# A change to a kernel

A Trainium2 kernel in Tile. Each change is traced through the code before it is run; then its result is given, and at the end why.

## The inputs

From the reference program:

~~~python
D_MODEL = 2048
BATCH = 1
SEQ = 256
DEPTH = 2
CHUNK = 64
Q_BLOCK = 128
EPS = 1e-6
N_BRANCH = 3
BRANCH_WIDTH = D_MODEL // 2
A_NOPE = 128
A_ROPE = 64
A_V = 128
A_HEADS = BRANCH_WIDTH // A_V
A_Q_RANK = D_MODEL // 4
A_KV_RANK = D_MODEL // 8
A_ROPE_THETA = 10000.0
B_DK = 64
B_DV = 128
B_HEADS = BRANCH_WIDTH // B_DV
B_ROT = B_DK // 4
B_ROPE_THETA = 500000.0
C_DH = 128
C_HEADS = BRANCH_WIDTH // C_DH
C_LEFT_CHUNKS = 8
C_BAND = (C_LEFT_CHUNKS + 1) * CHUNK
C_REL_MAX = 128
C_N_REL = (CHUNK - 1) + C_REL_MAX + 1
IN_SPLITS = (A_Q_RANK, A_KV_RANK, A_ROPE, BRANCH_WIDTH,
             B_HEADS * 2 * B_DK, B_HEADS * 2 * B_DK, B_HEADS * B_DV, BRANCH_WIDTH,
             C_HEADS * C_DH, C_HEADS * C_DH, C_HEADS * C_DH, BRANCH_WIDTH,
             N_BRANCH * D_MODEL)
D_IN = sum(IN_SPLITS)
SPLIT_POINTS = tuple(int(v) for v in np.cumsum(IN_SPLITS)[:-1])
kernel_name = "hybrid_mla_diff_chunkband_block"
_drawn_inputs = setup_inputs
def setup_inputs(seed: int = 0) -> dict:
    key = jax.random.key(seed)
    ks = jax.random.split(key, 18)
    def nrm(k, shape, scale):
        return jax.random.normal(k, shape, jnp.float32) * scale
    def gain(k, shape):
        return 1.0 + 0.02 * jax.random.normal(k, shape, jnp.float32)
    return {
        "x": nrm(ks[0], (BATCH, SEQ, D_MODEL), 1.0),
        "g_pre": gain(ks[1], (DEPTH, D_MODEL)),
        "w_in": nrm(ks[2], (DEPTH, D_MODEL, D_IN), D_MODEL ** -0.5),
        "a_g_cq": gain(ks[3], (DEPTH, A_Q_RANK)),
        "a_g_ckv": gain(ks[4], (DEPTH, A_KV_RANK)),
        "a_w_uq": nrm(ks[5], (DEPTH, A_Q_RANK, A_HEADS * (A_NOPE + A_ROPE)), A_Q_RANK ** -0.5),
        "a_w_ukv": nrm(ks[6], (DEPTH, A_KV_RANK, A_HEADS * (A_NOPE + A_V)), A_KV_RANK ** -0.5),
        "a_g_q": gain(ks[7], (DEPTH, A_NOPE + A_ROPE)),
        "a_g_k": gain(ks[8], (DEPTH, A_NOPE + A_ROPE)),
        "b_g_q": gain(ks[9], (DEPTH, B_DK)),
        "b_g_k": gain(ks[10], (DEPTH, B_DK)),
        "b_lam": nrm(ks[11], (DEPTH, 4, B_DK), 0.1),
        "b_g_sub": gain(ks[12], (DEPTH, B_DV)),
        "c_g_q": gain(ks[13], (DEPTH, C_DH)),
        "c_g_k": gain(ks[14], (DEPTH, C_DH)),
        "c_rel_bias": nrm(ks[15], (DEPTH, C_HEADS, C_N_REL), 0.2),
        "w_branch": nrm(ks[16], (DEPTH, N_BRANCH, BRANCH_WIDTH, D_MODEL), BRANCH_WIDTH ** -0.5),
        "w_out": nrm(ks[17], (DEPTH, D_MODEL, D_MODEL), D_MODEL ** -0.5),
    }
def setup_inputs(seed=0):
    import zlib
    import numpy as np
    out = dict(_drawn_inputs(seed))
    spreads = {}
    factors = {'g_pre': 3.761,
     'a_g_cq': 8.0,
     'a_g_ckv': 8.0,
     'a_g_q': 8.0,
     'a_g_k': 8.0,
     'b_g_q': 7.198,
     'b_g_k': 6.957,
     'b_g_sub': 8.0,
     'c_g_q': 8.0,
     'c_g_k': 8.0,
     'c_rel_bias': 4.613}
    for name, (base, spread) in spreads.items():
        noise = np.random.default_rng([zlib.crc32(name.encode()), seed]).standard_normal(out[name].shape)
        drawn = base * np.exp(spread * noise) if base else spread * noise
        out[name] = jnp.asarray(drawn.astype(out[name].dtype))
    for name, factor in factors.items():
        out[name] = (out[name] * factor).astype(out[name].dtype)
    return out
~~~

## The kernel

This version passes the check below. Parts that the changes do not touch are left out, as marked.

~~~python
import math
from contextlib import ExitStack
import concourse.bass as bass
import concourse.tile as tile
from concourse import mybir
from concourse._compat import with_exitstack
F32 = mybir.dt.float32
F32R = mybir.dt.float32r
AF = mybir.ActivationFunctionType
ALU = mybir.AluOpType
AX = mybir.AxisListType
P = 128
DEPTH = 2
SEQ = 256
DM = 2048
NT = SEQ // P
KT = DM // P
BW = 1024
HH = 4
EPS = 1e-6
BIG = 1e30
CHUNK = 64
A_SCALE = (128 + 64) ** -0.5
B_SCALE = 64 ** -0.5
C_SCALE = 128 ** -0.5
G_PRE, G_CQ, G_CKV = 0, 16, 20
G_AQ, G_AK, G_BQ, G_BK, G_BSUB, G_CQH, G_CKH = 22, 23, 24, 25, 26, 27, 28
NCOL = 29
T_AQC, T_AQS, T_AKC, T_AKS = 0, 64, 128, 192
T_BQC, T_BQS, T_BKC, T_BKS = 256, 272, 288, 304
NTAB = 320
NROW = NTAB + 256
NB = 383
def stream_plan():
    order = []
    for l in range(DEPTH):
        def win(name, lo, n):
            order.append(("w_in", l, lo, DM, n))
        win("cq", 0, 512)
        win("ckv", 512, 320)
        win("az", 832, 512)
        win("az", 832 + 512, 512)
        order.append(("uq", l, 0, 512, 512))
        order.append(("uq", l, 1024, 512, 512))
        order.append(("ukv", l, 0, 256, 512))
        order.append(("ukv", l, 1024, 256, 512))
        order.append(("uq", l, 512, 512, 512))
        order.append(("ukv", l, 512, 256, 512))
        order.append(("ukv", l, 1536, 256, 512))
        qb = 1856
        for hf in range(2):
            for s in (1, 0, 2, 3):
                win("b", qb + s * BW + hf * 512, 512)
        gb = 1856 + 8 * BW
        for j in range(4):
            win("g", gb + j * 512, 512)
            order.append(("br0", l, j * 512, BW, 512))
        qc = 1856 + 4 * BW
        for hf in range(2):
            for s in (1, 0, 3, 2):
                win("c", qc + s * BW + hf * 512, 512)
        for n in (1, 2):
            for j in range(4):
                win("g", gb + n * DM + j * 512, 512)
                order.append((f"br{n}", l, j * 512, BW, 512))
        for j in range(4):
# ... lines 67 to 69 left out
def trunk_kernel(ctx: ExitStack, tc: tile.TileContext, x, xT, w, cols, rows, tab, bias, ident_d, out):
    nc = tc.nc
    const = ctx.enter_context(tc.tile_pool(name="const", bufs=1))
    lay = ctx.enter_context(tc.tile_pool(name="lay", bufs=1))
    xgp = ctx.enter_context(tc.tile_pool(name="xgp", bufs=1))
    att = ctx.enter_context(tc.tile_pool(name="att", bufs=5))
    zp = ctx.enter_context(tc.tile_pool(name="zp", bufs=4))
    bigp = ctx.enter_context(tc.tile_pool(name="bigp", bufs=1))
    wrp = ctx.enter_context(tc.tile_pool(name="wrp", bufs=4))
    wsp = ctx.enter_context(tc.tile_pool(name="wsp", bufs=3))
    natp = ctx.enter_context(tc.tile_pool(name="natp", bufs=3))
    wk = ctx.enter_context(tc.tile_pool(name="wk", bufs=2))
    sm = ctx.enter_context(tc.tile_pool(name="sm", bufs=3))
    dram = ctx.enter_context(tc.tile_pool(name="dram", bufs=1, space=bass.MemoryType.DRAM))
    ps_m = ctx.enter_context(tc.tile_pool(name="ps_m", bufs=4, space=bass.MemoryType.PSUM))
    ps_s = ctx.enter_context(tc.tile_pool(name="ps_s", bufs=2, space=bass.MemoryType.PSUM))
    ps_t = ctx.enter_context(tc.tile_pool(name="ps_t", bufs=2, space=bass.MemoryType.PSUM))
    def att_tile(name, dt=F32R, shape=(P, 2, HH, SEQ)):
        return att.tile(list(shape), dt, tag="att", name=name)
    wfirst = wrp.tile([P, 2, 512], F32, tag="wr", name="l0cq_r0")
# ... lines 90 to 92 left out
    colt = const.tile([P, DEPTH, NCOL], F32, name="colt")
# ... lines 94 to 97 left out
    ones = const.tile([P, 2], F32, name="ones")
    nc.gpsimd.memset(ones, 1.0)
    nc.scalar.activation(ones[:, 1:2], ones[:, 0:1], AF.Copy)
    ident = const.tile([P, P], F32, name="ident")
    nc.gpsimd.dma_start(ident, ident_d)
    mhalf = const.tile([P, 16], F32, name="mhalf")
    nc.gpsimd.memset(mhalf, -0.5)
    maskt = const.tile([P, SEQ], F32, name="maskt")
    nc.gpsimd.memset(maskt, 0.0)
    nc.gpsimd.memset(maskt[0:CHUNK, P + CHUNK:], BIG)
    cgain = const.tile([P, DEPTH, 8], F32, name="cgain")
    warm = xgp.tile([P, 512], F32R, tag="xl3", name="warm")
    nc.vector.memset(warm.bitcast(F32), 0.0)
    wps = ps_t.tile([P, 512], F32, tag="t", name="wps")
    for i in range(12):
        nc.tensor.matmul(wps, warm[:, :P], warm, start=True, stop=True)
    state = {"off": 0, "n": 0}
    due = []
    away = set()
    def later(n, fn):
        due.append((state["n"] + n, fn))
    def run_due():
        state["n"] += 1
        for x in [x for x in due if x[0] <= state["n"]]:
            due.remove(x)
            x[1]()
    def matunit(lhs, K, N, name, pre=None):
        ps = [ps_m.tile([P, 512], F32, tag="mm", name=f"{name}_p{t}") for t in range(NT)]
        nk = K // P
        for c in range(nk // 2):
            if pre is not None:
                pre(c)
            o = state["off"]
            wr = wrp.tile([P, 2, 512], F32, tag="wr", name=f"{name}_r{c}") if o else wfirst
            state["off"] += 2 * P * N
            src = w[o:o + 2 * P * N].rearrange("(p k n) -> p k n", p=P, k=2)
            wh = wsp.tile([P, 2, 512], F32R, tag="wh", name=f"{name}_h{c}")
            wl = wsp.tile([P, 2, 512], F32R, tag="wl", name=f"{name}_l{c}")
            for ks in ((slice(0, 1), slice(1, 2)) if o == 0 else (slice(0, 2),)):
                if o:
                    state["last"] = nc.sync.dma_start(wr[:, ks, :N], src[:, ks, :])
                state["cast"] = nc.scalar.copy(wh[:, ks, :N], wr[:, ks, :N])
                nc.vector.tensor_tensor(out=wl[:, ks, :N], in0=wr[:, ks, :N], in1=wh[:, ks, :N].bitcast(F32),
                                        op=ALU.subtract)
            run_due()
            for k2 in range(2):
                kt = 2 * c + k2
                h, lo = lhs(kt)
                for t in range(NT):
                    ts = slice(t * P, (t + 1) * P)
                    first, last = kt == 0, kt == nk - 1
                    nc.tensor.matmul(ps[t][:, :N], h[:, ts], wh[:, k2, :N], start=first, stop=False)
                    nc.tensor.matmul(ps[t][:, :N], h[:, ts], wl[:, k2, :N], start=False, stop=False)
                    nc.tensor.matmul(ps[t][:, :N], lo[:, ts], wh[:, k2, :N], start=False, stop=last)
        return ps
    def split(dh, dl, src, gain=None):
        if gain is None:
            nc.scalar.copy(dh, src)
            nc.vector.tensor_tensor(out=dl, in0=src, in1=dh.bitcast(F32), op=ALU.subtract)
        else:
            nc.scalar.activation(dh, src, AF.Copy, scale=gain)
            nc.vector.scalar_tensor_tensor(out=dl, in0=src, scalar=gain, in1=dh.bitcast(F32),
                                           op0=ALU.mult, op1=ALU.subtract)
    def split_stacked(d0, d1, src, gain=None):
        a, b = slice(0, 64), slice(64, P)
        for hi, lo, d in ((a, b, d0), (b, a, d1)):
            if gain is None:
                nc.scalar.copy(d[hi], src[hi])
                nc.vector.tensor_tensor(out=d[lo], in0=src[hi], in1=d[hi].bitcast(F32), op=ALU.subtract)
            else:
                nc.scalar.activation(d[hi], src[hi], AF.Copy, scale=gain[hi])
                nc.vector.scalar_tensor_tensor(out=d[lo], in0=src[hi], scalar=gain[hi],
                                               in1=d[hi].bitcast(F32), op0=ALU.mult, op1=ALU.subtract)
    def split_twice(d0, d1, l0, l1, src):
        a, b = slice(0, 64), slice(64, P)
        for hi, lo, d, dl in ((a, b, d0, l0), (b, a, d1, l1)):
            for o in (hi, lo):
                nc.scalar.copy(d[o], src[hi])
                nc.vector.tensor_tensor(out=dl[o], in0=src[hi], in1=d[hi].bitcast(F32), op=ALU.subtract)
    def to_transposed(src, nblk, dh, dl, gain, name, per_block=False, put=None):
        for b0 in range(0, nblk, 2):
            pt = ps_t.tile([P, 2, SEQ], F32, tag="t", name=f"{name}_t{b0}")
            for b in range(2):
                for t in range(NT):
                    nc.tensor.transpose(out=pt[:, b, t * P:(t + 1) * P],
                                        in_=src(t)[:, (b0 + b) * P:(b0 + b + 1) * P], identity=ident)
            if put is not None:
                put(slice(b0, b0 + 2), pt)
            elif per_block:
                for b in range(2):
                    split(dh[:, b0 + b, :], dl[:, b0 + b, :], pt[:, b, :], gain(b0 + b))
            else:
                split(dh[:, b0:b0 + 2, :], dl[:, b0:b0 + 2, :], pt, gain)
    def nat_pair(name):
        return natp.tile([P, NT, 512], F32, tag="nat", name=name)
    def bounce(src, name, at, then=None, dst=None):
        turned = zp.tile([P, NT, 4, HH, 32], F32, tag="z", name=f"{name}_tu")
        scr = dram.tile([NT, P, 4, 128], F32, name=f"{name}_scr")
        for t in range(NT):
            nc.vector.transpose(turned[:, t].rearrange("p j b c -> p b j c"), src[:, t, :])
        dst = src if dst is None else dst
        flat = dst.rearrange("p t f -> p (t f)")
        away.add(name)
        def write():
            with tc.issue_after(state["last"].ins):
                nc.sync.dma_start(scr.rearrange("t p j f -> p t (j f)"), turned.rearrange("p t j b c -> p t (j b c)"))
        def read():
            sv = scr.rearrange("t (i r) j f -> j r (t i) f", r=32)
            with tc.issue_after(state["last"].ins):
                for j in range(4):
                    nc.sync.dma_start(flat[32 * j:32 * j + 32].rearrange("p (q f) -> p q f", f=128), sv[j])
            if then is None:
                away.remove(name)
        def use():
            with tc.issue_after(state["cast"].ins):
                then(flat)
            away.remove(name)
        later(at[0], write)
        later(at[1], read)
        if then is not None:
            later(at[2], use)
        return flat
    def bounced(z, b=None):
        v = z.rearrange("p (q b c) -> p q b c", b=HH, c=32)
        return v if b is None else v[:, :, b, :]
    def as_bounced(d):
        if len(d.shape) == 2:
            return d.rearrange("p (q c) -> p q c", c=32)
        return d.rearrange("p b (q c) -> p q b c", c=32)
    def from_bounced(z, dh, dl, gain, per_block=False, put=None):
        if per_block:
            for b in range(HH):
                split(as_bounced(dh[:, b, :]), as_bounced(dl[:, b, :]), bounced(z, b), gain(b))
            return
        if gain is not None:
            nc.scalar.activation(z, z, AF.Copy, scale=gain)
        if put is not None:
            put(bounced(z), as_bounced)
        else:
            split(as_bounced(dh), as_bounced(dl), bounced(z))
    def rstd(ss, n, width, name):
        nc.gpsimd.tensor_scalar(out=ss, in0=ss, scalar1=1.0 / width, scalar2=EPS, op0=ALU.mult, op1=ALU.add)
        nc.gpsimd.tensor_tensor(out=ss, in0=ss, in1=mhalf[:, :n], op=ALU.pow)
    def qk_natural(ps, gs, rcol, name):
        ng = 512 // gs
        pair = nat_pair(f"{name}_n")
        nats = [pair[:, t, :] for t in range(NT)]
        for t in range(NT):
            nc.scalar.copy(nats[t], ps[t])
        ss = sm.tile([P, NT, 8], F32, tag="ss", name=f"{name}_ss")
        for t in range(NT):
            sq = wk.tile([P, 512], F32, tag="sq", name=f"{name}_sq{t}")
            if rcol is None:
                nc.scalar.activation(sq, nats[t], AF.Square)
            else:
                nc.scalar.activation(sq, nats[t], AF.Square, scale=rcol[:, t:t + 1])
            nc.vector.tensor_reduce(out=ss[:, t, :ng], in_=sq.rearrange("p (g d) -> p g d", g=ng),
                                    axis=AX.X, op=ALU.add)
        for t in range(NT):
            rstd(ss[:, t, :ng], ng, gs, name)
            if rcol is not None:
                nc.gpsimd.tensor_tensor(out=ss[:, t, :ng], in0=ss[:, t, :ng],
                                        in1=rcol[:, t:t + 1].to_broadcast([P, ng]), op=ALU.mult)
            nc.vector.tensor_tensor(out=nats[t].rearrange("p (g d) -> p g d", g=ng),
                                    in0=nats[t].rearrange("p (g d) -> p g d", g=ng),
                                    in1=ss[:, t, :ng].unsqueeze(2).to_broadcast([P, ng, gs]), op=ALU.mult)
        return pair
    def rope(dst, src, ctab, stab, ng, half, eng, name):
        shp = [P, ng, 2 * half]
        hb = [P, ng, half]
        t1 = wk.tile([P, 512], F32, tag="sq", name=f"{name}_a")
        t2 = wk.tile([P, 512], F32, tag="sq", name=f"{name}_b")
        v1 = t1[:, :ng * 2 * half].rearrange("p (g d) -> p g d", g=ng)
        v2 = t2[:, :ng * 2 * half].rearrange("p (g d) -> p g d", g=ng)
        eng.tensor_tensor(out=v1, in0=src, in1=ctab.unsqueeze(1).to_broadcast(shp), op=ALU.mult)
        eng.tensor_tensor(out=v2[:, :, :half], in0=src[:, :, half:],
                          in1=stab[:, :half].unsqueeze(1).to_broadcast(hb), op=ALU.mult)
        eng.tensor_tensor(out=v2[:, :, half:], in0=src[:, :, :half],
                          in1=stab[:, half:].unsqueeze(1).to_broadcast(hb), op=ALU.mult)
        eng.tensor_tensor(out=dst, in0=v1, in1=v2, op=ALU.add)
    def vsplit(ps, rcol, name):
        v = att_tile(f"{name}_v", shape=(P, 2, NT, 512))
        for t in range(NT):
            split(v[:, 0, t, :], v[:, 1, t, :], ps[t], None if rcol is None else rcol[:, t:t + 1])
        return v
    def silu_gate(ps, rcol, name):
        z = zp.tile([P, NT, 512], F32, tag="z", name=name)
        for t in range(NT):
            nc.scalar.activation(z[:, t, :], ps[t], AF.Silu, scale=rcol[:, t:t + 1])
        return z
    def scores(parts, name):
        s = ps_s.tile([P, 512], F32, tag="s", name=name)
        for i, (a, b, both) in enumerate(parts):
            last = i == len(parts) - 1
            if both:
                nc.tensor.matmul(s[:, 0:SEQ].rearrange("p (m k) -> p m k", m=2), a[:, 0:P], b[:, :, 0:P],
                                 start=i == 0, stop=last)
            else:
                nc.tensor.matmul(s[:, 0:P], a[:, 0:P], b[:, 0, 0:P], start=i == 0, stop=last)
        todo = [(a, b[:, m, :]) for a, b, both in parts for m in range(1 + both)]
        for i, (a, b) in enumerate(todo):
            nc.tensor.matmul(s[:, SEQ:], a[:, P:SEQ], b, start=i == 0, stop=i == len(todo) - 1)
        return s
    def softmax_exp(s, add, mx, sums, name):
        p = wk.tile([P, 384], F32, tag="p", name=name, bufs=3)
        low = wk.tile([P, P], F32, tag="low", name=f"{name}_low")
        nc.vector.tensor_tensor(out=low, in0=s[:, P:SEQ], in1=add(0), op=ALU.add)
        for t in range(NT):
            so = s[:, 0:P] if t == 0 else s[:, SEQ:]
            o = slice(0, P) if t == 0 else slice(P, 384)
            nc.vector.tensor_tensor_reduce(out=so, in0=so, in1=low if t == 0 else add(t), scale=1.0, scalar=3e38,
                                           op0=ALU.add, op1=ALU.min, accum_out=mx[:, t:t + 1])
            nc.scalar.activation(p[:, o], so, AF.Exp, bias=mx[:, t:t + 1], scale=-1.0,
                                 accum_out=sums[:, t:t + 1])
        return p
    def p_transposed(p, name):
        pt = ps_t.tile([P, 512], F32, tag="t", name=f"{name}_pt")
        for b in range(3):
            nc.tensor.transpose(out=pt[:, b * P:(b + 1) * P], in_=p[:, b * P:(b + 1) * P], identity=ident)
        pp = wk.tile([P, 2, 384], F32R, tag="pp", name=f"{name}_pp")
        split(pp[:, 0, :], pp[:, 1, :], pt[:, :384])
        return pp
    def attend(p, v, hl, name):
        pp = p_transposed(p, name)
        o = ps_t.tile([P, NT, 2, P], F32, tag="t", name=f"{name}_o")
# ... lines 323 to 330 left out
        low = wk.tile([P, NT, P], F32, tag="olow", name=f"{name}_low")
# ... lines 332 to 334 left out
    def attend_transposed(p, v, hl, name):
        pp = p_transposed(p, name)
        o = ps_t.tile([P, 512], F32, tag="t", name=f"{name}_o")
# ... lines 338 to 345 left out
        low = wk.tile([P, NT, P], F32, tag="olow", name=f"{name}_low")
        nc.scalar.copy(low[:, 0, :], o[:, SEQ:384])
        nc.vector.tensor_tensor(out=o[:, P:SEQ], in0=o[:, P:SEQ], in1=low[:, 0, :], op=ALU.add)
        return o
    def mask_add(t):
        return maskt[:, P:] if t == 0 else maskt
    def simple_half(z, parts, v, add, name):
        zt = z
        assert f"{name}zT" not in away
        for hl in range(HH):
            n = f"{name}{hl}"
            mx = sm.tile([P, NT], F32, tag="mx", name=f"{n}_mx")
            su = sm.tile([P, NT], F32, tag="su", name=f"{n}_su")
            s = scores(parts(hl), f"{n}_s")
            p = softmax_exp(s, add(hl), mx, su, f"{n}_e")
            nc.vector.reciprocal(su, su)
            for t in range(NT):
                pc = p[:, 0:P] if t == 0 else p[:, P:384]
                nc.scalar.activation(pc, pc, AF.Copy, scale=su[:, t:t + 1])
            o = attend_transposed(p, v, hl, n)
            zc = bounced(zt, hl)
            nc.vector.tensor_tensor(out=zc, in0=as_bounced(o[:, :SEQ]), in1=zc, op=ALU.mult)
        return zt
    def diff_half(z, parts, v, nlam, name):
        for hl in range(HH):
            n = f"{name}{hl}"
            mx = sm.tile([P, 2, NT], F32, tag="mx2", name=f"{n}_mx")
            su = sm.tile([P, 2, NT], F32, tag="su2", name=f"{n}_su")
            rs = sm.tile([P, 2, NT], F32, tag="rs2", name=f"{n}_rs")
            cc = sm.tile([P, NT], F32, tag="cc", name=f"{n}_cc")
            ps = []
            for m in range(2):
                s = scores(parts(hl, m), f"{n}_s{m}")
                ps.append(softmax_exp(s, mask_add, mx[:, m, :], su[:, m, :], f"{n}_e{m}"))
            nc.vector.reciprocal(rs, su)
            nc.vector.scalar_tensor_tensor(out=cc, in0=su[:, 0, :], scalar=nlam, in1=rs[:, 1, :],
                                           op0=ALU.mult, op1=ALU.mult)
            p0, p1 = ps
            for t in range(NT):
                o = slice(0, P) if t == 0 else slice(P, 384)
                nc.vector.scalar_tensor_tensor(out=p0[:, o], in0=p1[:, o], scalar=cc[:, t:t + 1], in1=p0[:, o],
                                               op0=ALU.mult, op1=ALU.add)
            o = attend(p0, v, hl, n)
            ss = sm.tile([P, NT], F32, tag="ssb", name=f"{n}_ss")
            for t in range(NT):
                sq = wk.tile([P, 512], F32, tag="sq", name=f"{n}_sq{t}")
                nc.scalar.activation(sq[:, :P], o[:, t, :], AF.Square, scale=rs[:, 0, t:t + 1],
                                     accum_out=ss[:, t:t + 1])
            rstd(ss, NT, P, n)
            nc.gpsimd.tensor_tensor(out=ss, in0=ss, in1=rs[:, 0, :], op=ALU.mult)
            for t in range(NT):
                zc = z[:, t, hl * P:(hl + 1) * P]
                nc.vector.scalar_tensor_tensor(out=zc, in0=o[:, t, :], scalar=ss[:, t:t + 1], in1=zc,
                                               op0=ALU.mult, op1=ALU.mult)
    xg_next = None
    ssx = None
    x_src = x
    for l in range(DEPTH):
        lam_init = 0.8 - 0.6 * math.exp(-0.3 * l)
        def gcol(i, n=1):
            return colt[:, l, i:i + n]
        def xlhs(kt):
            return xgh[kt // 4][:, kt % 4, :], xgl[kt // 4][:, kt % 4, :]
        if l == 0:
            xgh = [xgp.tile([P, 4, SEQ], F32R, tag=f"xh{c}", name=f"xh0_{c}") for c in range(4)]
            xgl = [xgp.tile([P, 4, SEQ], F32R, tag=f"xl{c}", name=f"xl0_{c}") for c in range(4)]
        else:
            xgh, xgl = xg_next
        def first_split(c):
            if c:
                nc.sync.dma_start(xts[c // 2][:, 2 * (c % 2):2 * (c % 2) + 2, :], xT[:, 2 * c:2 * c + 2, :])
            for kt in (2 * c, 2 * c + 1):
                split(xgh[kt // 4][:, kt % 4, :], xgl[kt // 4][:, kt % 4, :], xts[kt // 4][:, kt % 4, :],
                      gcol(G_PRE + kt))
        def first_load():
            xn = bigp.tile([P, NT, 4, 512], F32, tag="big", name="xn")
            with tc.issue_after(state["last"].ins):
                nc.sync.dma_start(xn, x.rearrange("(t p) (j d) -> p t j d", p=P, j=4))
            return xn
        def first_norm(xn):
            ss = sm.tile([P, NT, 4], F32, tag="ssx", name="ssx0")
            with tc.issue_after(state["cast"].ins):
                for t in range(NT):
                    for j in range(4):
                        nc.scalar.activation(xn[:, t, j, :], xn[:, t, j, :], AF.Square,
                                             accum_out=ss[:, t, j:j + 1])
            return ss
        def norm_early(c):
            nonlocal ssx
            if c == 5:
                ssx = first_norm(xn)
        pcq = matunit(xlhs, DM, 512, f"l{l}cq", first_split if l == 0 else None)
        rcol = lay.tile([P, NT], F32, tag="rcol", name=f"rcol{l}")
# ... lines 439 to 443 left out
        rowt = wk.tile([P, 2, 512], F32, tag="g", name=f"rowt{l}").rearrange("p a b -> p (a b)")
        nc.sync.dma_start(rowt[:, :NROW], rows[l:l + 1, :].to_broadcast([P, NROW]))
        rt = lay.tile([P, NT, NTAB], F32, tag="rt", name=f"rt{l}")
        nc.sync.dma_start(rt, tab)
        nc.vector.tensor_tensor(out=rt, in0=rt, in1=rowt[:, :NTAB].unsqueeze(1).to_broadcast([P, NT, NTAB]),
                                op=ALU.mult)
        lam = lay.tile([P, 4], F32, tag="lam", name=f"lam{l}")
        lv = rowt[:, NTAB:NROW].rearrange("p (a b d) -> p a b d", a=2, b=2)
        lp = rowt[:, NROW:NROW + 128].rearrange("p (a d) -> p a d", a=2)
        nc.vector.tensor_tensor(out=lp, in0=lv[:, :, 0, :], in1=lv[:, :, 1, :], op=ALU.mult)
        nc.vector.tensor_reduce(out=lam[:, 0:2], in_=lp, axis=AX.X, op=ALU.add)
        nc.scalar.activation(lam[:, 0:2], lam[:, 0:2], AF.Exp)
        nc.vector.scalar_tensor_tensor(out=lam[:, 2:3], in0=lam[:, 1:2], scalar=-lam_init, in1=lam[:, 0:1],
                                       op0=ALU.add, op1=ALU.subtract)
        nlam = lam[:, 2:3]
        cg = cgain[:, l, :]
        for i, (g, s) in enumerate(((G_AQ, -A_SCALE), (G_BQ, -B_SCALE), (G_CQH, -C_SCALE),
                                    (G_BSUB, 1.0 - lam_init), (G_BK, 1.0))):
            nc.gpsimd.tensor_scalar(out=cg[:, i:i + 1], in0=gcol(g), scalar1=s, scalar2=0.0,
                                    op0=ALU.mult, op1=ALU.add)
        for i in (1, 4):
            for base in (0, 64):
                nc.gpsimd.memset(cg[base:base + 16, i:i + 1], 1.0)
        def in_unit(name, n=512):
            return matunit(xlhs, DM, n, f"l{l}{name}")
        ss = sm.tile([P, NT], F32, tag="sscq", name=f"sscq{l}")
        ncq = nat_pair(f"ncq{l}")
        for t in range(NT):
            sq = wk.tile([P, 512], F32, tag="sq", name=f"cq_sq{l}{t}")
            nc.scalar.activation(sq, pcq[t], AF.Square, scale=rcol[:, t:t + 1], accum_out=ss[:, t:t + 1])
            rstd(ss[:, t:t + 1], 1, 512, "cq")
            nc.gpsimd.tensor_tensor(out=ss[:, t:t + 1], in0=ss[:, t:t + 1], in1=rcol[:, t:t + 1], op=ALU.mult)
            nc.scalar.activation(ncq[:, t, :], pcq[t], AF.Copy, scale=ss[:, t:t + 1])
        abig = bigp.tile([P, 4, HH, SEQ], F32R, tag="big", name=f"abig{l}")
        cqh, cql = abig[:, 0], abig[:, 1]
        bounce(ncq, f"cqT{l}", (9, 11, 14),
               lambda z: from_bounced(z, cqh, cql, lambda b: gcol(G_CQ + b), per_block=True))
        if l:
            pkv = in_unit("ckv", 320)
        ss = sm.tile([P, NT, 2], F32, tag="sskv", name=f"sskv{l}")
        kvpair = nat_pair(f"nkv{l}")
        nkv = [kvpair[:, t, :] for t in range(NT)]
        for t in range(NT):
            sq = wk.tile([P, 512], F32, tag="sq", name=f"kv_sq{l}{t}")
            nc.scalar.activation(sq[:, :256], pkv[t][:, :256], AF.Square, scale=rcol[:, t:t + 1],
                                 accum_out=ss[:, t, 0:1])
            nc.scalar.activation(sq[:, 256:320], pkv[t][:, 256:320], AF.Square, scale=rcol[:, t:t + 1],
                                 accum_out=ss[:, t, 1:2])
            rstd(ss[:, t, 0:1], 1, 256, "kv")
            rstd(ss[:, t, 1:2], 1, 64, "kr")
            nc.gpsimd.tensor_tensor(out=ss[:, t, :], in0=ss[:, t, :], in1=rcol[:, t:t + 1].to_broadcast([P, 2]),
                                    op=ALU.mult)
            nat = nkv[t]
            nc.scalar.activation(nat[:, :256], pkv[t][:, :256], AF.Copy, scale=ss[:, t, 0:1])
            nc.scalar.activation(nat[:, 256:320], pkv[t][:, 256:320], AF.Copy, scale=ss[:, t, 1:2])
            kr0 = nat[:, 256:320].unsqueeze(1)
            rope(nat[:, 320:384].unsqueeze(1), kr0, rt[:, t, T_AKC:T_AKC + 64], rt[:, t, T_AKS:T_AKS + 64],
                 1, 32, nc.gpsimd, f"kr{l}{t}")
            nc.gpsimd.tensor_copy(nat[:, 256:320], nat[:, 320:384])
        kv = wk.tile([P, 4, SEQ], F32R, tag="g", name=f"ckv{l}")
        krt = lay.tile([P, 2, SEQ], F32R, tag="krt", name=f"krt{l}")
        to_transposed(lambda t: nkv[t], 2, kv[:, 0:2, :], kv[:, 2:4, :], lambda b: gcol(G_CKV + b), f"kvT{l}",
                      per_block=True)
        pt = ps_t.tile([P, 2, SEQ], F32, tag="t", name=f"krT{l}")
        for t in range(NT):
            nc.tensor.transpose(out=pt[:, 0, t * P:(t + 1) * P], in_=nkv[t][:, 256:384], identity=ident)
        split(krt[:, 0, :], krt[:, 1, :], pt[:, 0, :])
        def cqlhs(kt):
            return cqh[:, kt, :], cql[:, kt, :]
        def kvlhs(kt):
            return kv[:, kt, :], kv[:, 2 + kt, :]
        bh = [None, None]
        bl = [None, None]
        def b_split(z, hf, name, gain=None):
            bh[hf] = zp.tile([P, HH, SEQ], F32R, tag=f"bh{hf}", name=f"{name}h", bufs=1)
            bl[hf] = zp.tile([P, HH, SEQ], F32R, tag=f"bl{hf}", name=f"{name}l", bufs=1)
            assert not [x for x in away if x.startswith(name)]
            from_bounced(z, bh[hf], bl[hf], gain)
        za = [None, None]
        qr = [None, None]
        for hf in range(2):
            n = f"l{l}a{hf}"
            za[hf] = bounce(silu_gate(in_unit(f"az{hf}"), rcol, f"{n}z"), f"{n}zT", (7, 9))
        for hf in range(2):
            n = f"l{l}a{hf}"
            assert f"cqT{l}" not in away
            nat = qk_natural(matunit(cqlhs, 512, 512, f"{n}uq"), 128, None, f"{n}q")
            qt = att_tile(f"{n}q")
            qh, ql = qt[:, 0], qt[:, 1]
            to_transposed(lambda t: nat[:, t, :], HH, qh, ql, cg[:, 0:1], f"{n}qT")
            if hf == 0:
                natr = qk_natural(matunit(cqlhs, 512, 512, f"{n}ur"), 64, None, f"{n}r")
                for t in range(NT):
                    v = natr[:, t, :].rearrange("p (g d) -> p g d", g=8)
                    rope(v, v, rt[:, t, T_AQC:T_AQC + 64], rt[:, t, T_AQS:T_AQS + 64], 8, 32, nc.vector,
                         f"{n}rr{t}")
                for h2 in range(2):
                    q2 = qr[h2] = abig[:, 2 + h2]
                    to_transposed(lambda t: natr[:, t, h2 * 256:(h2 + 1) * 256], 2, None, None, None,
                                  f"{n}rT{h2}",
                                  put=lambda bs, pt: split_stacked(q2[:, 0:2, :], q2[:, 2:4, :], pt))
            natk = qk_natural(matunit(kvlhs, 256, 512, f"{n}uk"), 128, None, f"{n}k")
            kt2 = att_tile(f"{n}k")
            to_transposed(lambda t: natk[:, t, :], HH, kt2[:, 0], kt2[:, 1], gcol(G_AK), f"{n}kT")
            v = vsplit(matunit(kvlhs, 256, 512, f"{n}uv"), None, f"{n}v")
            def parts(hl):
                qs = qr[hf][:, (hl % 2) * 2 + hl // 2, :]
                return [(qh[:, hl, :], kt2[:, :, hl, :], True), (qs, krt, True), (ql[:, hl, :], kt2[:, :, hl, :], False)]
            za[hf] = simple_half(za[hf], parts, v, lambda hl: mask_add, n)
        for hf in range(2):
            b_split(za[hf], hf, f"l{l}a{hf}")
        zb = [None, None]
        for hf in range(2):
            n = f"l{l}b{hf}"
            op = {}
            for i, nm in ((1, "k"), (0, "q")):
                nat = qk_natural(in_unit(f"b{hf}{nm}"), 64, rcol, f"{n}{nm}")
                c0 = T_BQC if i == 0 else T_BKC
                for t in range(NT):
                    v = nat[:, t, :].rearrange("p (g d) -> p g d", g=8)[:, :, :16]
                    rope(v, v, rt[:, t, c0:c0 + 16], rt[:, t, c0 + 16:c0 + 32], 8, 8, nc.gpsimd, f"{n}{nm}r{t}")
                if nm == "k":
                    d = [att_tile(f"{n}{nm}{m}") for m in range(2)]
                    put = lambda pt, v, d=d: split_twice(v(d[0][:, 0]), v(d[1][:, 0]), v(d[0][:, 1]), v(d[1][:, 1]), pt)
                else:
                    d = att_tile(f"{n}{nm}")
                    d = [d[:, 0], d[:, 1]]
                    put = lambda pt, v, d=d: split_stacked(v(d[0]), v(d[1]), pt)
                bounce(nat, f"{n}{nm}T", (11, 13, 15),
                       lambda z, i=i, put=put: from_bounced(z, None, None, cg[:, 1:2] if i == 0 else cg[:, 4:5], put=put))
                op[nm] = d
            v = vsplit(in_unit(f"b{hf}v"), rcol, f"{n}v")
            zb[hf] = silu_gate(in_unit(f"b{hf}z"), rcol, f"{n}z")
            def bparts(hl, m):
                return [(op["q"][m][:, hl, :], op["k"][m][:, :, hl, :], True)]
            assert not {f"{n}kT", f"{n}qT"} & away
            diff_half(zb[hf], bparts, v, nlam, n)
            zb[hf] = bounce(zb[hf], f"{n}bT", (20, 22))
        yacc = bigp.tile([P, NT, DM], F32, tag="big", name=f"yacc{l}")
        yh = [None] * 4
        yl = [None] * 4
        def gate_branch(n):
            for j in range(4):
                nm = f"l{l}n{n}j{j}"
                js = slice(j * 512, (j + 1) * 512)
                pg = in_unit(f"g{n}{j}")
                g = wk.tile([P, NT, 512], F32, tag="g", name=f"{nm}g")
                for t in range(NT):
                    nc.scalar.activation(g[:, t, :], pg[t], AF.Sigmoid, scale=rcol[:, t:t + 1])
                pb = matunit(lambda kt: (bh[kt // 4][:, kt % 4, :], bl[kt // 4][:, kt % 4, :]), BW, 512, f"{nm}b")
                for t in range(NT):
                    dst = yacc[:, t, js] if n == 0 else g[:, t, :]
                    nc.vector.tensor_tensor(out=dst, in0=pb[t], in1=g[:, t, :], op=ALU.mult)
                    if n > 0:
                        nc.vector.tensor_tensor(out=yacc[:, t, js], in0=yacc[:, t, js], in1=g[:, t, :],
                                                op=ALU.add)
                if n == 2:
                    yt = att_tile(f"{nm}y")
                    yh[j], yl[j] = yt[:, 0], yt[:, 1]
                    if j < 3:
                        yz = zp.tile([P, NT, 512], F32, tag="z", name=f"{nm}yz")
                        bounce(yacc[:, :, js], f"{nm}yT", (9, 11, 13),
                               lambda z, yt=yt: from_bounced(z, yt[:, 0], yt[:, 1], None), yz)
                    else:
                        to_transposed(lambda t: yacc[:, t, js], 4, yh[j], yl[j], None, f"{nm}yT")
        gate_branch(0)
        for hf in range(2):
            b_split(zb[hf], hf, f"l{l}b{hf}", cg[:, 3:4])
        zc = [None, None]
        for hf in range(2):
            n = f"l{l}c{hf}"
            bt = wk.tile([P, HH, SEQ], F32, tag="g", name=f"{n}bias")
            for h in range(HH):
                nc.gpsimd.dma_start(bt[:, h, :], bass.AP(
                    tensor=bias.tensor, offset=bias.offset + (l * 8 + hf * HH + h) * NB, ap=[[1, P], [1, SEQ]]))
            nc.scalar.activation(bt, bt, AF.Copy, scale=-1.0)
            nc.gpsimd.memset(bt[0:CHUNK, :, 0:CHUNK], BIG)
            op = {}
            for i, nm in ((1, "k"), (0, "q")):
                nat = qk_natural(in_unit(f"c{hf}{nm}"), 128, rcol, f"{n}{nm}")
                th = op[nm] = att_tile(f"{n}{nm}")
                bounce(nat, f"{n}{nm}T", (8, 10, 12), lambda z, th=th, i=i: from_bounced(
                    z, th[:, 0], th[:, 1], cg[:, 2:3] if i == 0 else gcol(G_CKH)))
            zc[hf] = bounce(silu_gate(in_unit(f"c{hf}z"), rcol, f"{n}z"), f"{n}zT", (6, 8))
            v = vsplit(in_unit(f"c{hf}v"), rcol, f"{n}v")
            assert not {f"{n}kT", f"{n}qT"} & away
            def cparts(hl):
                q, k = op["q"], op["k"][:, :, hl, :]
                return [(q[:, 0, hl, :], k, True), (q[:, 1, hl, :], k, False)]
            def cadd(hl):
                return lambda t: bt[:, hl, P - 1::-1] if t == 0 else bt[:, hl, ::-1]
            zc[hf] = simple_half(zc[hf], cparts, v, cadd, n)
        gate_branch(1)
        for hf in range(2):
            b_split(zc[hf], hf, f"l{l}c{hf}")
        gate_branch(2)
        xres = bigp.tile([P, NT, DM], F32, tag="big", name=f"xres{l}")
        nc.gpsimd.dma_start(xres, x_src.rearrange("(t p) d -> p t d", p=P))
        more = l + 1 < DEPTH
        if more:
            xscr = dram.tile([SEQ, DM], F32, name=f"xscr{l}")
            ssx = sm.tile([P, NT, 4], F32, tag="ssx", name=f"ssx{l + 1}")
            xg_next = ([None] * 4, [None] * 4)
        dstv = (xscr if more else out).rearrange("(t p) d -> p t d", p=P)
        for j in range(4):
            js = slice(j * 512, (j + 1) * 512)
            po = matunit(lambda kt: (yh[kt // 4][:, kt % 4, :], yl[kt // 4][:, kt % 4, :]), DM, 512, f"l{l}o{j}")
            for t in range(NT):
                nc.vector.tensor_tensor(out=xres[:, t, js], in0=po[t], in1=xres[:, t, js], op=ALU.add)
                if more:
                    sq = wk.tile([P, 512], F32, tag="sq", name=f"x_sq{l + 1}{t}{j}")
                    nc.scalar.activation(sq, xres[:, t, js], AF.Square, accum_out=ssx[:, t, j:j + 1])
                if not more:
                    nc.sync.dma_start(dstv[:, t, js], xres[:, t, js])
            if more:
                nc.gpsimd.dma_start(dstv[:, :, js], xres[:, :, js])
            if more:
                xg_next[0][j] = xgp.tile([P, 4, SEQ], F32R, tag=f"xh{j}", name=f"xh{l + 1}_{j}")
                xg_next[1][j] = xgp.tile([P, 4, SEQ], F32R, tag=f"xl{j}", name=f"xl{l + 1}_{j}")
                def gx(b, j=j, l=l):
                    return colt[:, l + 1, G_PRE + 4 * j + b:G_PRE + 4 * j + b + 1]
                if j < 3:
                    bounce(xres[:, :, js], f"x{l + 1}T{j}", (7, 9, 11),
                           lambda z, j=j, gx=gx: from_bounced(z, xg_next[0][j], xg_next[1][j], gx, per_block=True),
                           nat_pair(f"x{l + 1}n{j}"))
                else:
                    to_transposed(lambda t: xres[:, t, js], 4, xg_next[0][j], xg_next[1][j], gx, f"x{l + 1}T{j}",
                                  per_block=True)
        if more:
            x_src = xscr
    assert not due and not away
def _pack(inputs):
    import numpy as np
# ... lines 677 to 688 left out
    o = 0
    for name, l, lo, k, n in plan:
        blk = src[name][l, :, lo:lo + n].reshape(k // 256, 2, P, n).transpose(0, 2, 1, 3)
        w[o:o + k * n].reshape(k // 256, P, 2, n)[...] = blk
        o += k * n
# ... lines 694 to 696 left out
    for l in range(DEPTH):
        cols[:, l, G_PRE:G_PRE + 16] = a["g_pre"][l].reshape(16, P).T
        cols[:, l, G_CQ:G_CQ + 4] = a["a_g_cq"][l].reshape(4, P).T
        cols[:, l, G_CKV:G_CKV + 2] = a["a_g_ckv"][l].reshape(2, P).T
        cols[:, l, G_AQ] = a["a_g_q"][l, :128]
# ... lines 702 to 707 left out
        parts = []
# ... lines 709 to 712 left out
    def rope_const(dim, theta, s):
        e = np.arange(0, dim, 2, dtype=np.float32) / np.float32(dim)
        inv = np.float32(1) / (np.float64(theta) ** e.astype(np.float64)).astype(np.float32)
        ang = np.arange(SEQ, dtype=np.float32)[:, None] * inv[None, :]
        c, sn = np.cos(ang), np.sin(ang)
        return [(np.concatenate([c, c], -1) * s).astype(f), (np.concatenate([-sn, sn], -1) * s).astype(f)]
# ... lines 719 to 725 left out
def kernel(**inputs):
# ... lines 727 to 731 left out
    args = [nc.dram_tensor(k, v.shape, mybir.dt.from_np(v.dtype), kind="ExternalInput").ap()
            for k, v in arrays.items()]
    args.append(nc.dram_tensor("out", (SEQ, DM), F32, kind="ExternalOutput").ap())
# ... lines 735 to 739 left out
~~~

## The check

Each version is built for the chip and then run in the instruction-level simulator with its race detector on. The run must end, and the outputs must be finite and agree with the reference within bounds. A version can fail by a data race, a semaphore race, a deadlock, NaN or inf, wrong values, a read of memory that it has not written, or a refusal by the build. The simulator fills memory that was never written with NaN and refuses most reads of bytes that still belong to an earlier tile. Tile gives a tile its slot at its first write; tiles of one tag take their slots in the order in which the code first writes them, while other ready work may be reordered; a deadlock over slots is found when the kernel is built.

## Change 1, to the kernel above

~~~diff
--- before.py
+++ after.py
@@ -39,11 +39,11 @@
         win("cq", 0, 512)
         win("ckv", 512, 320)
         win("az", 832, 512)
-        win("az", 832 + 512, 512)
         order.append(("uq", l, 0, 512, 512))
         order.append(("uq", l, 1024, 512, 512))
         order.append(("ukv", l, 0, 256, 512))
         order.append(("ukv", l, 1024, 256, 512))
+        win("az", 832 + 512, 512)
         order.append(("uq", l, 512, 512, 512))
         order.append(("ukv", l, 512, 256, 512))
         order.append(("ukv", l, 1536, 256, 512))
@@ -208,33 +208,40 @@
                     nc.sync.dma_start(flat[32 * j:32 * j + 32].rearrange("p (q f) -> p q f", f=128), sv[j])
             if then is None:
                 away.remove(name)
-        def use():
+        def use(b0):
             with tc.issue_after(state["cast"].ins):
-                then(flat)
-            away.remove(name)
+                then(flat, slice(b0, b0 + 2))
+            if b0:
+                away.remove(name)
         later(at[0], write)
         later(at[1], read)
         if then is not None:
-            later(at[2], use)
+            later(at[2], lambda: use(0))
+            later(at[2] + 1, lambda: use(2))
         return flat
-    def bounced(z, b=None):
-        v = z.rearrange("p (q b c) -> p q b c", b=HH, c=32)
-        return v if b is None else v[:, :, b, :]
+    def bounced(z, b):
+        return z.rearrange("p (q b c) -> p q b c", b=HH, c=32)[:, :, b, :]
     def as_bounced(d):
         if len(d.shape) == 2:
             return d.rearrange("p (q c) -> p q c", c=32)
         return d.rearrange("p b (q c) -> p q b c", c=32)
-    def from_bounced(z, dh, dl, gain, per_block=False, put=None):
-        if per_block:
-            for b in range(HH):
-                split(as_bounced(dh[:, b, :]), as_bounced(dl[:, b, :]), bounced(z, b), gain(b))
-            return
-        if gain is not None:
-            nc.scalar.activation(z, z, AF.Copy, scale=gain)
+    def from_bounced(z, bs, dh, dl, gain, put=None):
         if put is not None:
-            put(bounced(z), as_bounced)
+            nc.scalar.activation(bounced(z, bs), bounced(z, bs), AF.Copy, scale=gain)
+            put(bounced(z, bs), lambda d: as_bounced(d[:, bs, :]))
+        elif gain is None:
+            split(as_bounced(dh[:, bs, :]), as_bounced(dl[:, bs, :]), bounced(z, bs))
         else:
-            split(as_bounced(dh), as_bounced(dl), bounced(z))
+            one = not callable(gain)
+            if one:
+                nc.scalar.activation(as_bounced(dh[:, bs, :]), bounced(z, bs), AF.Copy, scale=gain)
+            for b in range(bs.start, bs.stop):
+                g = gain if one else gain(b)
+                h, lo, zb = as_bounced(dh[:, b, :]), as_bounced(dl[:, b, :]), bounced(z, b)
+                if not one:
+                    nc.scalar.activation(h, zb, AF.Copy, scale=g)
+                nc.vector.scalar_tensor_tensor(out=lo, in0=zb, scalar=g, in1=h.bitcast(F32),
+                                               op0=ALU.mult, op1=ALU.subtract)
     def rstd(ss, n, width, name):
         nc.gpsimd.tensor_scalar(out=ss, in0=ss, scalar1=1.0 / width, scalar2=EPS, op0=ALU.mult, op1=ALU.add)
         nc.gpsimd.tensor_tensor(out=ss, in0=ss, in1=mhalf[:, :n], op=ALU.pow)
@@ -280,10 +287,13 @@
         for t in range(NT):
             split(v[:, 0, t, :], v[:, 1, t, :], ps[t], None if rcol is None else rcol[:, t:t + 1])
         return v
+    def gates(z, ps, rcol, func):
+        i = nc.scalar.activation(z[:, 1, :], ps[1], func, scale=rcol[:, 1:2])
+        with tc.issue_after(i.ins):
+            nc.scalar.activation(z[:, 0, :], ps[0], func, scale=rcol[:, 0:1])
     def silu_gate(ps, rcol, name):
         z = zp.tile([P, NT, 512], F32, tag="z", name=name)
-        for t in range(NT):
-            nc.scalar.activation(z[:, t, :], ps[t], AF.Silu, scale=rcol[:, t:t + 1])
+        gates(z, ps, rcol, AF.Silu)
         return z
     def scores(parts, name):
         s = ps_s.tile([P, 512], F32, tag="s", name=name)
@@ -477,7 +487,7 @@
         abig = bigp.tile([P, 4, HH, SEQ], F32R, tag="big", name=f"abig{l}")
         cqh, cql = abig[:, 0], abig[:, 1]
         bounce(ncq, f"cqT{l}", (9, 11, 14),
-               lambda z: from_bounced(z, cqh, cql, lambda b: gcol(G_CQ + b), per_block=True))
+               lambda z, bs: from_bounced(z, bs, cqh, cql, lambda b: gcol(G_CQ + b)))
         if l:
             pkv = in_unit("ckv", 320)
         ss = sm.tile([P, NT, 2], F32, tag="sskv", name=f"sskv{l}")
@@ -518,15 +528,15 @@
             bh[hf] = zp.tile([P, HH, SEQ], F32R, tag=f"bh{hf}", name=f"{name}h", bufs=1)
             bl[hf] = zp.tile([P, HH, SEQ], F32R, tag=f"bl{hf}", name=f"{name}l", bufs=1)
             assert not [x for x in away if x.startswith(name)]
-            from_bounced(z, bh[hf], bl[hf], gain)
+            for b0 in (0, 2):
+                from_bounced(z, slice(b0, b0 + 2), bh[hf], bl[hf], gain)
         za = [None, None]
         qr = [None, None]
         for hf in range(2):
             n = f"l{l}a{hf}"
-            za[hf] = bounce(silu_gate(in_unit(f"az{hf}"), rcol, f"{n}z"), f"{n}zT", (7, 9))
-        for hf in range(2):
-            n = f"l{l}a{hf}"
-            assert f"cqT{l}" not in away
+            za[hf] = bounce(silu_gate(in_unit(f"az{hf}"), rcol, f"{n}z"), f"{n}zT", (6, 8))
+            az_end = state["n"]
+            assert hf == 0 or f"cqT{l}" not in away
             nat = qk_natural(matunit(cqlhs, 512, 512, f"{n}uq"), 128, None, f"{n}q")
             qt = att_tile(f"{n}q")
             qh, ql = qt[:, 0], qt[:, 1]
@@ -546,12 +556,12 @@
             kt2 = att_tile(f"{n}k")
             to_transposed(lambda t: natk[:, t, :], HH, kt2[:, 0], kt2[:, 1], gcol(G_AK), f"{n}kT")
             v = vsplit(matunit(kvlhs, 256, 512, f"{n}uv"), None, f"{n}v")
-            def parts(hl):
+            def parts(hl, hf=hf, qh=qh, ql=ql, kt2=kt2):
                 qs = qr[hf][:, (hl % 2) * 2 + hl // 2, :]
                 return [(qh[:, hl, :], kt2[:, :, hl, :], True), (qs, krt, True), (ql[:, hl, :], kt2[:, :, hl, :], False)]
-            za[hf] = simple_half(za[hf], parts, v, lambda hl: mask_add, n)
-        for hf in range(2):
-            b_split(za[hf], hf, f"l{l}a{hf}")
+            def attention(hf=hf, parts=parts, v=v, n=n):
+                b_split(simple_half(za[hf], parts, v, lambda hl: mask_add, n), hf, n)
+            later(az_end + 10 - state["n"], attention)
         zb = [None, None]
         for hf in range(2):
             n = f"l{l}b{hf}"
@@ -569,8 +579,9 @@
                     d = att_tile(f"{n}{nm}")
                     d = [d[:, 0], d[:, 1]]
                     put = lambda pt, v, d=d: split_stacked(v(d[0]), v(d[1]), pt)
-                bounce(nat, f"{n}{nm}T", (11, 13, 15),
-                       lambda z, i=i, put=put: from_bounced(z, None, None, cg[:, 1:2] if i == 0 else cg[:, 4:5], put=put))
+                at = (11, 13, 15) if hf == 0 else (16, 18, 20) if nm == "k" else (12, 14, 15)
+                bounce(nat, f"{n}{nm}T", at, lambda z, bs, i=i, put=put: from_bounced(
+                    z, bs, None, None, cg[:, 1:2] if i == 0 else cg[:, 4:5], put=put))
                 op[nm] = d
             v = vsplit(in_unit(f"b{hf}v"), rcol, f"{n}v")
             zb[hf] = silu_gate(in_unit(f"b{hf}z"), rcol, f"{n}z")
@@ -578,7 +589,7 @@
                 return [(op["q"][m][:, hl, :], op["k"][m][:, :, hl, :], True)]
             assert not {f"{n}kT", f"{n}qT"} & away
             diff_half(zb[hf], bparts, v, nlam, n)
-            zb[hf] = bounce(zb[hf], f"{n}bT", (20, 22))
+            zb[hf] = bounce(zb[hf], f"{n}bT", (28, 30))
         yacc = bigp.tile([P, NT, DM], F32, tag="big", name=f"yacc{l}")
         yh = [None] * 4
         yl = [None] * 4
@@ -588,8 +599,7 @@
                 js = slice(j * 512, (j + 1) * 512)
                 pg = in_unit(f"g{n}{j}")
                 g = wk.tile([P, NT, 512], F32, tag="g", name=f"{nm}g")
-                for t in range(NT):
-                    nc.scalar.activation(g[:, t, :], pg[t], AF.Sigmoid, scale=rcol[:, t:t + 1])
+                gates(g, pg, rcol, AF.Sigmoid)
                 pb = matunit(lambda kt: (bh[kt // 4][:, kt % 4, :], bl[kt // 4][:, kt % 4, :]), BW, 512, f"{nm}b")
                 for t in range(NT):
                     dst = yacc[:, t, js] if n == 0 else g[:, t, :]
@@ -603,7 +613,7 @@
                     if j < 3:
                         yz = zp.tile([P, NT, 512], F32, tag="z", name=f"{nm}yz")
                         bounce(yacc[:, :, js], f"{nm}yT", (9, 11, 13),
-                               lambda z, yt=yt: from_bounced(z, yt[:, 0], yt[:, 1], None), yz)
+                               lambda z, bs, yt=yt: from_bounced(z, bs, yt[:, 0], yt[:, 1], None), yz)
                     else:
                         to_transposed(lambda t: yacc[:, t, js], 4, yh[j], yl[j], None, f"{nm}yT")
         gate_branch(0)
@@ -622,8 +632,8 @@
             for i, nm in ((1, "k"), (0, "q")):
                 nat = qk_natural(in_unit(f"c{hf}{nm}"), 128, rcol, f"{n}{nm}")
                 th = op[nm] = att_tile(f"{n}{nm}")
-                bounce(nat, f"{n}{nm}T", (8, 10, 12), lambda z, th=th, i=i: from_bounced(
-                    z, th[:, 0], th[:, 1], cg[:, 2:3] if i == 0 else gcol(G_CKH)))
+                bounce(nat, f"{n}{nm}T", (8, 10, 12), lambda z, bs, th=th, i=i: from_bounced(
+                    z, bs, th[:, 0], th[:, 1], cg[:, 2:3] if i == 0 else gcol(G_CKH)))
             zc[hf] = bounce(silu_gate(in_unit(f"c{hf}z"), rcol, f"{n}z"), f"{n}zT", (6, 8))
             v = vsplit(in_unit(f"c{hf}v"), rcol, f"{n}v")
             assert not {f"{n}kT", f"{n}qT"} & away
@@ -664,7 +674,7 @@
                     return colt[:, l + 1, G_PRE + 4 * j + b:G_PRE + 4 * j + b + 1]
                 if j < 3:
                     bounce(xres[:, :, js], f"x{l + 1}T{j}", (7, 9, 11),
-                           lambda z, j=j, gx=gx: from_bounced(z, xg_next[0][j], xg_next[1][j], gx, per_block=True),
+                           lambda z, bs, j=j, gx=gx: from_bounced(z, bs, xg_next[0][j], xg_next[1][j], gx),
                            nat_pair(f"x{l + 1}n{j}"))
                 else:
                     to_transposed(lambda t: xres[:, t, js], 4, xg_next[0][j], xg_next[1][j], gx, f"x{l + 1}T{j}",
~~~

### Trace

1. Hunks in order.
 - `stream_plan`: the second `az` win moves behind the first four `uq`/`ukv` blocks.
 - `bounce`: `use(b0)` runs twice, at `at[2]` and `at[2] + 1`; `away` is cleared by the second.
 - `bounced`, `from_bounced`: take a block slice; a gain is applied in the split.
 - `gates`: t=1 before t=0, for `z` and `g` tiles and two `mm` banks.
 - cq lambda: new signature, times (9, 11, 14) kept, writes `abig` (tag `big`, bufs=1).
 - `b_split`: two slices.
 - Branch A: three loops become one, `zT` times (6, 8), assert becomes `hf == 0 or ...`, attention is deferred to `az_end + 10`.
 - Branch B: times (16,18,20), (12,14,15), and `bT` (28, 30).
 - y, c and x lambdas: new signature.

2. Does the stream order still match the units? The code now asks az0, uq(0), ur(1024), uk(0), uv(1024), az1, uq(512), uk(512), uv(1536). The plan gives az 832, uq 0, uq 1024, ukv 0, ukv 1024, az 1344, uq 512, ukv 512, ukv 1536. Offsets and sizes agree.

3. Shapes of the sliced split. `bounced(z, slice(0,2))` is [P, 8, 2, 32]. `as_bounced(d[:, bs, :])` turns [P, 2, 256] into [P, 8, 2, 32]. With an integer block both are [P, 8, 32]. In the `put` path, `v(d[0][:, 0])` is a [P, 4, 256] view, sliced to two blocks, and the partition slices in `split_stacked` and `split_twice` still fall on dim 0. These agree.

4. Gains. For `one` true the activation writes `dh` for both blocks from unscaled z, and each `scalar_tensor_tensor` computes z*g - h, so lo is the residue. For a callable gain, each b has its own activation first. The `gain is None` case calls `split`. No block is scaled twice, since `activation(z, z, ...)` is gone outside `put`, and there each slice is scaled once.

5. `gates`: both halves of z are still written, each with its own `rcol` column. The added edge runs from the t=1 to the t=0 activation on ScalarE, in traced order, so it makes no cycle.

6. Timing of cqT in layer 1. Call the counter at the `bounce(ncq, ...)` line n0. `if l: pkv = in_unit("ckv", 320)` runs 8 chunks, az0 another 8, so n0+16 is reached before uq. `use(0)` fires at n0+14, `use(2)` at n0+15. cqh and cql are complete before `cqlhs` reads them.

7. Timing of cqT in layer 0. Here `if l:` is false, so nothing printed at that line advances the counter. `pkv` for l=0 is read at `nkv`; its only possible source is the left-out lines 439 to 443, which lie ahead of the bounce (their wording is not guessed at, and any unit in them has run before n0). With cq and ckv at 8 chunks each, n0 = 16. Between the bounce and branch A only transposes, ropes and splits occur, none of which calls `run_due`.
 - az0: 8 chunks, n = 17..24.
 - `write` is due at 16+9 = 25, `read` at 27, `use(0)` at 30, `use(2)` at 31.
 - The old code ran az0 and az1 first, reaching n = 32, past its single use at 30.

8. What does the new first A unit read? `matunit(cqlhs, 512, 512, "l0a0uq")` has nk = 4, two chunks. Chunk 0: `run_due` makes n = 25, which issues only `write` (turned to scr). Then `h, lo = lhs(kt)` gives `cqh[:, 0, :]` and `cql[:, 0, :]`, and `nc.tensor.matmul(ps[t][:, :N], h[:, ts], ...)` reads them. Chunk 1: n = 26, nothing due, kt 2 and 3 read. At this point the `read` DMA of the bounce at n = 27 has not even been traced.

9. Does anybody else write those bytes before? `abig` has four quarters; 0 and 1 are cqh and cql, written only by `from_bounced` in `use`. Quarters 2 and 3 are written by the `put` of `qr`, after ur. The slot's earlier holder is `xn`, a different tile with the same tag. So the eight stationary slices read by l0a0uq have no writer under the name `abig0` at that point in program order.

10. Could Tile reorder the later write ahead? Dependencies are tracked from traced order; the later ScalarE write into `cqh` becomes a write after read behind the matmuls. It cannot feed them. In addition `matunit(..., "l0a0ur")`, n = 27, 28, reads the same slices, also before n = 30; `uk` and `uv` bring n to 30. Four reading chunks in all precede the fill.

11. Is there a guard that stops it at trace time? The assert was `f"cqT{l}" not in away`; it now reads `assert hf == 0 or ...`, so with hf = 0 it is satisfied although `cqT0` is still in `away`. At hf = 1, n = 24 + 6 + 8 = 38, past 31, and it holds. Tracing therefore continues with the early read in place.

12. Remaining deferrals. hf=0: az_end = 24, zT read at 32, attention at 34, inside az1; `l0a0zT` has left `away`. `parts`, `v`, `n` are bound by default arguments. The sixth `att` tile (v of hf=1) is written after attention 0 is traced, so five slots suffice. For hf=1, az_end = 38, units end at 42, attention at 48 inside b0k, before the two `att` tiles of b0k are written at the later use. Closed.

13. Branch B: hf=0, bounces at m+8 and m+16 finish by m+24 and m+32, the last chunk of the z unit. hf=1: k at 8+21 = 29, q at 16+16 = 32. Both asserts hold. `bT` at 30 fits, since b1 runs 32 chunks and `gate_branch(0)` 48.

14. The c uses end at 21 and 29 of 32. For y with j=2, the uses come at +13 and +14, that is chunks 0 and 1 of o0, while `yh[2]` is read at chunk 4. For x with j=2, the last use is at +12 and chunk 4 of the next cq unit is at +13. These hold.

15. Weighing. The shape, stream and other timing questions close. One fault stands, on every schedule: layer 0's first two uq units read cqh and cql four to five counts before their first writer. Finite wrong values or NaN would be what such a read carries further, but the read itself comes first: it touches bytes of `abig0` that nothing has written, in a slot last held by `xn`. The forecast is a refused read of unwritten or foreign memory. A slot cycle or a plain builder refusal is the smaller alternative, since the tile is read before the write that gives it its slot.

Verdict before the run: it reads memory that it has not written, or goes out of bounds (chance of passing: 4 in 100).

### Result

The version read memory that it had not written, or went out of bounds.

~~~text
RuntimeError: Attempt to read data for sbuf tensor abig0_520 (id: 81) accessed memory that's potentially conflicting with
  - xn_327 (line 431, id: 48)
~~~

## Trying a fix

Steps 7 to 9 found it: `abig0` is read by `l0a0uq` at counts 25 and 26, while `use` first writes it at 30, so the slot still holds `xn`. Layer 0 has eight counts after the bounce; times (3, 5, 7) fill `cqh` and `cql` by then, and the assert guards `hf == 0` again.

~~~diff
--- before.py
+++ after.py
@@ -487,5 +487,5 @@
         abig = bigp.tile([P, 4, HH, SEQ], F32R, tag="big", name=f"abig{l}")
         cqh, cql = abig[:, 0], abig[:, 1]
-        bounce(ncq, f"cqT{l}", (9, 11, 14),
+        bounce(ncq, f"cqT{l}", (9, 11, 14) if l else (3, 5, 7),
                lambda z, bs: from_bounced(z, bs, cqh, cql, lambda b: gcol(G_CQ + b)))
         if l:
@@ -537,5 +537,5 @@
             za[hf] = bounce(silu_gate(in_unit(f"az{hf}"), rcol, f"{n}z"), f"{n}zT", (6, 8))
             az_end = state["n"]
-            assert hf == 0 or f"cqT{l}" not in away
+            assert f"cqT{l}" not in away
             nat = qk_natural(matunit(cqlhs, 512, 512, f"{n}uq"), 128, None, f"{n}q")
             qt = att_tile(f"{n}q")
~~~

In layer 0 `write`, `read` and the two `use` calls fall 3, 5, 7 and 8 counts after the bounce, all inside `az0`, so `abig0` is filled before `l0a0uq`. Layer 1 ends at 15 of 16 counts, so the full assert holds. The `use` calls take no new tile, and `ncq` and its turned copy are freed sooner. The remaining risk is a fault later in the change that the early refusal hid. Chance of passing: 88 in 100.

The patched version passed the check.

The pass confirms that `cqh` and `cql` are filled in time; the patched version was not run on a chip. The patch cures the fault: in layer 0 it moves `write` from nine counts after the bounce to three, and shortens the gap from `read` to `use` from three counts to two. The assert was not tested alone. "The `use` calls take no new tile" holds only of `tile()` calls: the first makes `abig`'s first write, which takes its slot. "`use` first writes it at 30" holds only of `cqh` and `cql`: in the failed version the `put` of `qr` writes the other half of `abig0` after `ur`, before `use` runs. For the same reason "`abig0` is filled before `l0a0uq`" is true only of `cqh` and `cql`. Counts 25, 26 and 30 rest on left-out lines.

## Why change 1 failed

The deciding rule comes from the code and the message: for most reads, these matmuls' included, the bytes of a tile that are read must be written, in traced order, before the read, and Tile orders only what was traced. Before the change, the 16 counts of az0 and az1 and the full assert protected these lines. A chip would be harmed too (not run): the matmuls precede the writes in the code, so they would multiply whatever the slot holds.

The trace in hindsight. The forecast was right. Step 8 decided it, with steps 9 and 11 closing the missing writer and the disarmed assert. Step 15 is false in "layer 0's first two uq units read cqh and cql four to five counts before their first writer": slice by slice the lead is five counts for uq and three for ur. Step 7's "only transposes, ropes and splits" leaves out the squares, the scaled copies and `rstd`, none of which calls `run_due` either. The absolute counts in step 7 rest on left-out lines for `pkv`; the counts relative to the bounce do not need them. That the patched version passed fits steps 2 to 6 and 12 to 14, as far as the simulator goes.

To carry over. When units are moved earlier in a stream whose fills are deferred by a count, recount for each layer the chunks between the deferral and the first reader. Treat an assert relaxed in the same change as the first place to count.
